# A change to a kernel

A Trainium2 kernel in raw Bass. Each change is traced through the code before it is run; then its result is given, and at the end why.

## The inputs

From the reference program:

~~~python
D_MODEL = 2048
BATCH = 1
SEQ = 512
DEPTH = 1
MIX_W = D_MODEL
ATT_W = MIX_W // 2
HEAD_DIM = 128
N_ATT_HEADS = ATT_W // HEAD_DIM
CONV_W = MIX_W // 4
CONV_TAPS = 3
POOL_W = MIX_W - ATT_W - CONV_W
POOL_WINDOWS = (2, 4, 8, 16)
POOL_GROUP = POOL_W // len(POOL_WINDOWS)
Q_BLOCK = 128
LN_EPS = 1e-5
DEEPNORM_ALPHA = (2 * DEPTH) ** 0.25
DEEPNORM_BETA = (8 * DEPTH) ** -0.25
IN_WIDTHS = (ATT_W, ATT_W, ATT_W, ATT_W, N_ATT_HEADS,
             CONV_W, CONV_W, CONV_W, CONV_W, POOL_W, POOL_W)
IN_W = sum(IN_WIDTHS)
IN_SPLITS = tuple(sum(IN_WIDTHS[:i + 1]) for i in range(len(IN_WIDTHS) - 1))
CHUNK = 64
D_MIX = D_MODEL
ATTN_WIDTH = D_MIX // 2
SSD_WIDTH = D_MIX - ATTN_WIDTH
ATTN_HEAD_DIM = 128
ATTN_Q_HEADS = ATTN_WIDTH // ATTN_HEAD_DIM
ATTN_KV_HEADS = 2
ROPE_THETA = 500000.0
ROPE_PARTIAL_DIV = 4
IDX_HEADS = 16
IDX_HEAD_DIM = 64
IDX_TOPK_MAX = 256
SSD_HEAD_DIM = 64
SSD_HEADS = SSD_WIDTH // SSD_HEAD_DIM
SSD_GROUPS = 4
SSD_STATE = 128
SSD_CONV = 4
def setup_inputs(seed=0):
    out = dict(first_inputs(seed))
    for name, value in second_inputs(seed + 1).items():
        if name != "x":
            out[name + "_2"] = value
    return out
def setup_inputs(seed=0):
    import zlib
    import numpy as np
    out = dict(_drawn_inputs(seed))
    spreads = {}
    factors = {'pool_scale': 4.027, 'conv_b_2': 8.0, 'd_skip_2': 2.692, 'ln_b_2': 5.569}
    for name, (base, spread) in spreads.items():
        noise = np.random.default_rng([zlib.crc32(name.encode()), seed]).standard_normal(out[name].shape)
        drawn = base * np.exp(spread * noise) if base else spread * noise
        out[name] = __import__('jax').numpy.asarray(drawn.astype(out[name].dtype))
    for name, factor in factors.items():
        out[name] = (out[name] * factor).astype(out[name].dtype)
    return out
~~~

## The kernel

This version passes the check below. Parts that the changes do not touch are left out, as marked.

~~~python
from contextlib import ExitStack, contextmanager
import concourse.bass as bass
from concourse import mybir
import numpy as np
P = 128
S = 512
D = 2048
QB = S // P
KT = D // P
UNIT = 1024
UK = UNIT // P
HEADS = 8
SSD_HEADS = 16
GROUPS = 4
# ... lines 15 to 26 left out
T_MISC = T_BACK1 + 16
T_SSD = T_MISC + 1
T_IDX = T_SSD + 6 * GROUPS
T_KV = T_IDX + 8
T_HEAD2 = T_KV + 4
# ... lines 32 to 40 stand in the diff
NPAR = 0
for _name, _n in (("b_f", 1), ("conv_w", 12), ("pool_scale", 4), ("conv_w2", 64), ("conv_b2", 16),
                  ("dt_bias", 1), ("a_log", 1), ("d_skip", 8), ("norm_w", 8), ("inv_count", 16), ("ln1_g", KT), ("ln1_b", KT)):
    PC[_name] = NPAR
    NPAR += _n
class Steps:
    def __init__(self, eng, sem):
        self.eng, self.sem, self.n, self.off = eng, sem, 0, 0
    def __call__(self, ins):
        ins.then_inc(self.sem, 1)
# ... lines 51 to 63 left out
def tile_at(first, n, i=0, per=0):
    return (first + n) // 2 + i * (per // 2), (first + n) % 2
BACK_ORDER = [list(range(12)) + [15, 14, 13, 12], list(range(4)) + list(range(8, 16)) + list(range(4, 8))]
EARLY = 4
def block_kernel(nc, x_t, x_rows, w_fg, stream, params, pool_w, ln1, ln2, rope_idx, rope_qk, out):
    fp32, fp32r = mybir.dt.float32, mybir.dt.float32r
    ACT, ALU, AX = mybir.ActivationFunctionType, mybir.AluOpType, mybir.AxisListType.X
    MULT, ADD, SUB, MIN, MAX = ALU.mult, ALU.add, ALU.subtract, ALU.min, ALU.max
    h_rows = nc.dram_tensor("h_rows", [S, D], fp32, kind="Internal").ap()
    decay_dram = nc.dram_tensor("decay_dram", [2 * SSD_HEADS, S], fp32, kind="Internal").ap()
    cum_dram = nc.dram_tensor("cum_dram", [HEADS, S], fp32, kind="Internal").ap()
    with ExitStack() as ctx:
        def sb(name, shape, dt=fp32):
            return ctx.enter_context(nc.sbuf_tensor(name, shape, dt))
        def sem(name):
            return ctx.enter_context(nc.semaphore(name))
# ... lines 80 to 89 stand in the diff
        gT = sb("gT", [P, S])
        gate = sb("gate", [P, S])
        tmp = sb("tmp", [P, S])
        padded = sb("padded", [P, 16 + S])
# ... lines 94 to 96 left out
        wide = sb("wide", [P, D])
        rope_q = sb("rope_q", [P, 2, S])
        ident = sb("ident", [P, P])
        upper = sb("upper", [P, P])
# ... lines 101 to 104 left out
        cumN = sb("cumN", [P, QB, 16])
        dtN = sb("dtN", [P, QB, 16])
        wN = sb("wN", [P, QB, 16])
        ecumN = sb("ecumN", [P, QB, 16])
        widxN = sb("widxN", [P, QB, 16])
# ... lines 110 to 113 left out
        stats = sb("stats", [P, QB, 4, 6])
        mv = sb("mv", [P, QB, 2])
        rstd = sb("rstd", [P, QB, 2])
# ... lines 117 to 122 stand in the diff
        gamma = probsT[:, :, :].rearrange("p a b -> p (a b)")
        beta = wide[:, :]
        gamma1 = [kT[:, 0, :], kT[:, 1, :], rope_q[:, 0, :], rope_q[:, 1, :]]
        beta1 = [vN[:, 0, :, :].rearrange("p j n -> p (j n)"), vN[:, 1, :, :].rearrange("p j n -> p (j n)"), qT, vT]
        xdt = wide[:, 0:1024].rearrange("p (c f) -> p c f", c=QB)
        states = wide[:, 1024:2048].rearrange("p (c f) -> p c f", c=QB)
# ... lines 129 to 140 stand in the diff
        Z = [[probsT[:, 0, :], probsT[:, 1, :]], [feats[:, 4, :], feats[:, 5, :]]]
        LB = [rope_q[:, 0, :], rope_q[:, 1, :], vN[:, 0, :, :].rearrange("p j n -> p (j n)"), gate[:, :]]
        EB = [probsT[:, 3, :], qT[:, :], kT[:, 0, :], kT[:, 1, :]]
        SQ = [tmp[:, :], probsT[:, 2, :]]
        QI = [probs[:, 0, :], probs[:, 1, :], probs[:, 2, :], probs[:, 3, :], probsT[:, 0, :], probsT[:, 1, :],
              feats[:, 0, :], feats[:, 1, :]]
        RELU = [[tmp, qT, vT], [gT, probsT[:, 2, :], probsT[:, 3, :]]]
        banks = [ctx.enter_context(nc.psum_tensor(f"bank{i}", [P, S], fp32)) for i in range(8)]
        ACC, B, O, M = banks[0:2], banks[2:6], banks[6], banks[7]
# ... lines 150 to 153 left out
        raw_loaded = [sem(f"raw_loaded{s}") for s in range(4)]
        hi_ready, lo_ready, unit_used = sem("hi_ready"), sem("lo_ready"), sem("unit_used")
        acc_taken = sem("acc_taken")
# ... lines 157 to 170 left out
        feat_done = sem("feat_done")
        v_turned, v_ready = sem("v_turned"), sem("v_ready")
        pool_in, pool_done = sem("pool_in"), sem("pool_done")
# ... lines 174 to 180 stand in the diff
        ln1_loaded = [sem(f"ln1_loaded{db}") for db in range(4)]
        decay_kept, decay_loaded = sem("decay_kept"), [sem(f"decay_loaded{r}") for r in range(4)]
        prep_turn, prep_turned = sem("prep_turn"), sem("prep_turned")
        prep_ready, decay_spread = sem("prep_ready"), sem("decay_spread")
        idx_roped, idx_scored, idx_summed = sem("idx_roped"), sem("idx_scored"), sem("idx_summed")
# ... lines 186 to 192 stand in the diff
        @block.sync
        def _(sp):
            def load(m, s):
                sp.dma_start(raw[:, s, :], stream[at(4 * m + s - 2), :, :].rearrange("u p n -> p (u n)"))\
                    .then_inc(raw_loaded[s], 16)
            def load_x(c):
                k0, k1 = X_CUTS[c]
                sp.dma_start(feats[:, k0:k1, :], x_t[:, k0:k1, :]).then_inc(x_loaded[c], 16)
# ... lines 201 to 214 left out
            def load_next(m, s):
                sp.wait_ge(lo_ready, 4 * m + s - 7)
                load(m, s)
            def load_decay(g, of, bufs):
                for r in range(4):
                    row = SSD_HEADS * of + 4 * g + r
                    sp.dma_start(bufs[r], decay_dram[row:row + 1, :].to_broadcast([P, S])).then_inc(decay_loaded[r], 16)
# ... lines 222 to 239 left out
            sp.wait_ge(rows_stored, STORED[1])
        @block.gpsimd
        def _(pool):
# ... lines 243 to 246 left out
            nc.gpsimd.memset(w_hi[:, 0:2, :].bitcast(fp32), 0.0).then_inc(fg_zeroed, 1)
# ... lines 248 to 252 left out
            select(upper[:, :], ALU.is_ge, 0.0, 0, [[1, P]], -1)
            step(nc.gpsimd.memset(last_row[:, :], 0.0))
            select(last_row[:, :], ALU.not_equal, 1.0, -(P - 1), [[0, P]], 1)
            step(nc.gpsimd.memset(padded[:, 0:16], 0.0))
            nc.gpsimd.memset(ones[:, :], 1.0).then_inc(consts, 1)
            def low_part(m, s):
                pool.wait_ge(hi_ready, 4 * m + s - 3)
                nc.gpsimd.tensor_sub(w_lo[:, s, :], raw[:, s, :], w_hi[:, s, :].bitcast(fp32)).then_inc(lo_ready, 1)
            def low_parts(start, end):
# ... lines 262 to 276 stand in the diff
                return nc.tensor.matmul(o, a, b, start=start, stop=stop)
            def turn(o, a):
                k = a.shape[0]
                return nc.tensor.transpose(o, a, ident[0:k, 0:k])
            def project_first():
                pe.wait_ge(first_ready, 2)
                for e in range(KT):
# ... lines 284 to 287 left out
                    hi, lo = w_hi[:, 2 + u, P * k:P * k + P], w_lo[:, 2 + u, P * k:P * k + P]
                    mm(M[:, :], fg_w[:, e, :], planes_hi[:, e, :], e == 0, False)
                    fg_last = mm(M[:, :], fg_w[:, e, :], planes_lo[:, e, :], False, e == KT - 1)
                    if k == UK - 1:
                        fg_last.then_inc(unit_used, 1)
                    mm(ACC[1][:, :], hi, planes_hi[:, e, :], e == 0, False)
                    mm(ACC[1][:, :], hi, planes_lo[:, e, :], False, False)
                    last = mm(ACC[1][:, :], lo, planes_hi[:, e, :], False, e == KT - 1)
                last.then_inc(unit_used, 2)
            def project(tile, acc_before, planes_cut=None, between=None):
                m, p = tile
                if acc_before is not None:
                    pe.wait_ge(acc_taken, acc_before)
                for u in range(2):
                    s = 2 * p + u
                    pe.wait_ge(lo_ready, 4 * m + s - 3)
                    for k in range(UK):
# ... lines 305 to 307 left out
                        hi, lo = w_hi[:, s, P * k:P * k + P], w_lo[:, s, P * k:P * k + P]
                        mm(ACC[p][:, :], hi, planes_hi[:, e, :], e == 0, False)
                        mm(ACC[p][:, :], hi, planes_lo[:, e, :], False, False)
                        last = mm(ACC[p][:, :], lo, planes_hi[:, e, :], False, e == KT - 1)
                    last.then_inc(unit_used, 1)
                    if u == 0 and between is not None:
                        between()
            def project_half(tile, half, acc_before=None):
                m, p = tile
                if acc_before is not None:
                    pe.wait_ge(acc_taken, acc_before)
                tokens = slice(256 * half, 256 * half + 256)
                for u in range(2):
                    s = 2 * p + u
                    if half == 0:
                        pe.wait_ge(lo_ready, 4 * m + s - 3)
                    for k in range(UK):
# ... lines 325 to 327 left out
                        hi, lo = w_hi[:, s, P * k:P * k + P], w_lo[:, s, P * k:P * k + P]
# ... lines 329 to 343 left out
            def head_pv(a, g, dst=O):
                pe.wait_ge(probsT_ready, a + 1)
                for j in range(QB):
                    last = mm(dst[:, P * j:S], vN[:, g, j, :], probsT[:, j, P * j:S], j == 0, j == QB - 1)
                last.then_inc(pv_done, 1)
            def turn_v(dst, src):
                for j in range(QB):
                    last = turn(dst[:, P * j:P * j + P], src[:, P * j:P * j + P])
                last.then_inc(v_turned, 1)
            def turn_head_v(h):
                pe.wait_ge(acc_taken, T_HEAD1 + 4 * h + 3)
                turn_v(M, vT)
            def attn_start1(a):
                pe.wait_ge(acc_taken, T_HEAD1 + 4 * a + 2)
# ... lines 358 to 364 left out
            def turn_cum():
                pe.wait_ge(cum_ready, 1)
                for i in range(QB):
                    last = turn(O[:, 8 * i:8 * i + 8], cumT[0:HEADS, P * i:P * i + P])
                last.then_inc(cum_turned, 1)
# ... lines 370 to 373 left out
            for h in range(1, HEADS):
                a = h - 1
                first = T_HEAD1 + 4 * h
# ... lines 377 to 395 left out
            def pool_window(g):
                pe.wait_ge(pool_in, 4 - g)
                mm(O[:, :], poolw[:, g, :], tmp[:, :]).then_inc(pool_done, 1)
            for n, g in enumerate((3, 2, 1, 0)):
                project(tile_at(T_POOL, 2 * n), T_POOL + 2 * n - 1)
# ... lines 401 to 417 stand in the diff
                            pe.wait_ge(lo_ready, 4 * m + s - 3)
                            for k in range(2):
                                n = 4 * q + 2 * u + k
# ... lines 421 to 441 stand in the diff
            def turn_rows(r):
                pe.wait_ge(rows_scaled, r + 1)
                pe.wait_ge(rest_scaled, r + 1)
                if r == 0:
                    pe.wait_ge(rows_taken, 12)
                if r == 2:
                    pe.wait_ge(rows_taken, 16)
                for b in range(4):
                    if r == 1:
                        pe.wait_ge(planes_ready, 32 + b + 1)
                    if r == 2 and b >= 2:
                        pe.wait_ge(planes_ready, 32 + 4 + b - 1)
                    if r == 3:
                        pe.wait_ge(planes_ready, 32 + 4 + b + 3)
                    for k in range(4):
# ... lines 457 to 463 stand in the diff
            turn_rows(2)
            project_half(tile_at(T_SSD, 0), 0)
            turn_rows(3)
            project_half(tile_at(T_MISC, 0), 1)
            project_half(tile_at(T_SSD, 0), 1)
            def prepare():
                pe.wait_ge(prep_turn, 5)
                srcs = [cumT[:, :]] + [bias[0:SSD_HEADS, k, :] for k in range(4)]
                for k, src in enumerate(srcs):
                    for i in range(QB):
                        c = 64 * k + 16 * i
                        last = turn(M[:, c:c + 16], src[:, P * i:P * i + P])
                last.then_inc(prep_turned, 1)
            def spread_decay():
                pe.wait_ge(prep_ready, 1)
                mm(O[:, 0:64], last_row[:, :], ecumN[:, :, :].rearrange("p c h -> p (c h)")).then_inc(decay_spread, 1)
            def idx_scores(t):
                pe.wait_ge(idx_roped, t + 1)
                for i in range(1, QB):
# ... lines 483 to 485 left out
                    for half in range(2):
                        lanes = slice(64 * half, 64 * half + 64)
                        if t == 0 and SCORES[half][i - 1] is M:
                            pe.wait_ge(ssd_exp, EXP_STEPS * (GROUPS - 1) + 5)
                        mm(SCORES[half][i - 1][:, 0:n], QI[t][lanes, P * i:n], k_idx[lanes, 0:n]).then_inc(idx_scored, 1)
            def ssd_tile(n):
                project(tile_at(T_SSD, n), T_SSD + n - SK - 1)
            def ssd_turn(g):
                xbc = XBC[g % 2]
                pe.wait_ge(silu_done, 4 * g + 4)
                for c in range(QB):
                    chunk = slice(P * c, P * c + P)
                    last = mm(B[0][:, chunk], xbc[:, 0, chunk], xbc[:, 1, chunk])
                last.then_inc(ssd_mm, 1)
                for src, dst in ((0, B[3]), (2, O), (3, M)):
                    if src == 3 and g:
                        pe.wait_ge(ssd_exp, EXP_STEPS * (g - 1) + 5)
                    for c in range(QB):
                        chunk = slice(P * c, P * c + P)
                        last = turn(dst[:, chunk], xbc[:, src, chunk])
                    last.then_inc(ssd_mm, 1)
            def ssd_states(g):
                pe.wait_ge(ssd_vec, VEC_STEPS * g + 3)
                for c in range(QB - 1):
                    dst = (B[3] if c < 2 else O)[:, 256 * (c % 2):256 * (c % 2) + 256]
                    last = mm(dst, vT[:, P * c:P * c + P], states[:, c, :])
                last.then_inc(ssd_mm, 1)
            def ssd_head(g, r):
                pe.wait_ge(ssd_vec, VEC_STEPS * g + 9 + r)
                lanes = slice(64 * (r % 2), 64 * (r % 2) + 64)
                dst, L, E = B[1 + r // 2], LB[r], EB[r]
# ... lines 517 to 562 left out
            pe.wait_ge(acc_taken, T_KV + 4 - SK)
# ... lines 564 to 581 left out
            pe.wait_ge(acc_taken, T_BACK2 - SK)
# ... lines 583 to 585 left out
        def _(act):
            step = Steps(act, act_steps)
            def signal(ins, s, value):
                ins.then_inc(s, 1)
                act.wait_ge(s, value)
            def round_first(u, value):
                act.wait_ge(raw_loaded[2 + u], 16)
                signal(nc.scalar.activation(w_hi[:, 2 + u, :], raw[:, 2 + u, :], ACT.Copy), first_hi, value)
# ... lines 594 to 605 stand in the diff
                signal(nc.scalar.activation(dst, ACC[p][:, :], func), acc_taken, count)
            def take_gate(tile, count):
                take(tile, gate[:, :], count, ACT.Silu)
# ... lines 609 to 617 left out
            def load_cum_row(a):
                act.dma_start(cum_rows, cum_dram[a:a + 1, :].to_broadcast([P, S])).then_inc(cum_loaded, 16)
            def cut_hi(k, value):
                signal(nc.scalar.activation(planes_hi[:, k, :], feats[:, k, :], ACT.Copy), plane_hi, value)
            def cut_early(blk, first):
                act.wait_ge(unit_used, 2 * first - 1)
                act.wait_ge(feat_done, 24 * blk + EARLY)
# ... lines 625 to 642 left out
            act.wait_ge(unit_used, 2)
# ... lines 644 to 708 left out
            def back_and_norm(blk, first, rows_in, after_cut):
                act.wait_ge(unit_used, 2 * first)
                act.wait_ge(feat_done, 16 * blk + 15)
                for n in range(EARLY, KT):
                    if n == KT - 1:
                        turn_round(tile_at(first, 0))
                        turn_round(tile_at(first, 1))
                        act.wait_ge(feat_done, 16 * (blk + 1))
# ... lines 717 to 719 left out
                def load_resid(db):
                    act.dma_start(resid[db % 2][:, :, :],
                                  rows_in[:, S * db:S * db + S].rearrange("(m p) d -> p m d", p=P))\
                        .then_inc(resid_loaded[db % 2], 16)
                if blk:
                    act.wait_ge(rows_stored, STORED[0])
                load_resid(0)
                load_resid(1)
                if blk:
                    for db in range(4):
                        cols = slice(S * db, S * db + S)
                        act.dma_start(gamma1[db][:, :], ln1[0:1, cols].to_broadcast([P, S])).then_inc(ln1_loaded[db], 16)
                        act.dma_start(beta1[db][:, :], ln1[1:2, cols].to_broadcast([P, S])).then_inc(ln1_loaded[db], 16)
                    act.dma_start(gamma, ln2[0:1, :].to_broadcast([P, D])).then_inc(ln_loaded, 16)
                    act.dma_start(beta, ln2[1:2, :].to_broadcast([P, D])).then_inc(ln_loaded, 16)
                for db in range(4):
# ... lines 736 to 744 stand in the diff
                    act.wait_ge(var_ready, n)
                    signal(nc.scalar.activation(rstd[:, r, 0:1], mv[:, r, 1:2], ACT.Sqrt, bias=EPS), root_ready, n)
                def scale_rows(r, part):
                    n = 4 * blk + r + 1
                    act.wait_ge(rstd_ready, n)
# ... lines 750 to 758 stand in the diff
                    for b in range(4):
                        n, bank = 4 * r + b + 1, TURNED[r][b]
                        if b < 2:
                            act.wait_ge(rows_turned, n)
                            for k in range(4):
                                cols, e = bank[:, P * k:P * k + P], 4 * b + k
                                ins = nc.scalar.activation(cols, cols, ACT.Identity,
# ... lines 766 to 773 left out
                def store_z(r):
                    act.wait_ge(rest_scaled, r + 1)
                    act.dma_start(h_rows[P * r:P * r + P, :], row(r)).then_inc(rows_stored, 16)
                if blk == 0:
# ... lines 778 to 784 left out
                    turn_round(tile_at(first, 14))
                    cut_turned(1)
                    turn_round(tile_at(first, 15))
                    root(3)
                    scale_rows(3, half_row(3, 0))
                    cut_turned(2)
                    cut_turned(3)
                    for r in range(QB):
                        store_z(r)
# ... lines 794 to 800 stand in the diff
            back_and_norm(0, T_BACK1, x_rows, {EARLY: lambda: turn_round(tile_at(T_POOL, 7))})
            SK = BACK_TILES
            act.wait_ge(planes_ready, 48)
            turn_round(tile_at(T_MISC, 0))
            take(tile_at(T_MISC, 0), gT[:, :], T_MISC - SK + 1)
            R = [bias[0:SSD_HEADS, k, :] for k in range(4)]
# ... lines 807 to 810 left out
            act.wait_ge(prep_turn, 3)
            step(nc.scalar.activation(R[1], R[1], ACT.Exp))
# ... lines 813 to 842 stand in the diff
            def ssd_root(g):
                act.wait_ge(ssd_mm, MM_STEPS * g + 10)
                n = EXP_STEPS * g + 5
                signal(nc.scalar.activation(gT[:, :], M[:, :], ACT.Ln, bias=EPS, scale=1.0 / 256), ssd_exp, n)
# ... lines 847 to 857 left out
            for it in range(GROUPS + 1):
                for k in range(6):
                    ssd_tile(it, k)
# ... lines 861 to 867 stand in the diff
            turn_round(t)
            act.dma_start(rope_q[:, :, :], rope_qk).then_inc(rope_q_loaded, 16)
            ssd_root(GROUPS - 1)
            act.wait_ge(feat_done, 16 + 2 * GROUPS)
            take(t, QI[6], T_IDX - SK + 7)
            t = tile_at(T_IDX, 7)
            turn_round(t)
            take(t, QI[7], T_IDX - SK + 8)
# ... lines 876 to 893 left out
            def head_tiles2(h):
# ... lines 895 to 907 left out
                act.wait_ge(feat_done, 16 + 2 * GROUPS + h)
# ... lines 909 to 915 left out
        def _(dve):
            V = nc.vector
            step = Steps(dve, dve_steps)
            def signal(ins, s, value):
                ins.then_inc(s, 1)
                dve.wait_ge(s, value)
            def stt(o, a, scalar, b, op0, op1):
                return V.scalar_tensor_tensor(out=o, in0=a, scalar=scalar, in1=b, op0=op0, op1=op1)
            def waited():
                dve.sem_inc(waits_passed, 1)
            def col(name, i=0):
                return par[:, at(PC[name] + i)]
# ... lines 928 to 1011 left out
            def conv_mixer(j):
                dve.wait_ge(acc_taken, T_CONV + 4 * j + 4)
# ... lines 1014 to 1026 left out
            for n, g in enumerate((3, 2, 1, 0)):
# ... lines 1028 to 1030 left out
                dve.wait_ge(acc_taken, T_POOL + 2 * n + 2)
                src = padded
                for lev in range(g + 1):
                    dst = bufs[lev % 2]
                    sh = 1 << lev
                    step(V.tensor_add(dst[:, 16:16 + S], src[:, 16:16 + S], src[:, 16 - sh:16 - sh + S]))
                    src = dst
# ... lines 1038 to 1044 left out
            def back_and_norm(blk, first):
                def take_rows(db, r):
                    signal(stt(feats[:, 4 * r + db, :], resid[db % 2][:, r, :], ALPHA, BACK_SETS[blk][db % 2][r][:, :],
                               MULT, ADD), rows_taken, 16 * blk + 4 * db + r + 1)
                    step(V.bn_stats(stats[:, r, db, :], feats[:, 4 * r + db, :]))
                def scales(r):
                    n = 4 * blk + r + 1
                    dve.wait_ge(root_ready, n)
                    step(V.reciprocal(rstd[:, r, 0:1], rstd[:, r, 0:1]))
# ... lines 1054 to 1066 stand in the diff
                    else:
                        dve.wait_ge(unit_used, 2 * (first + 16))
                    take_rows(3, r)
                    signal(V.bn_aggr(mv[:, r, :], stats[:, r, :, :]), var_ready, 4 * blk + r + 1)
                def scale_rest(r):
                    part = half_row(r, 1)
                    signal(V.tensor_scalar(part, part, rstd[:, r, 0:1], rstd[:, r, 1:2], MULT, ADD), rest_scaled, r + 1)
                def scale_turned(r):
                    for b in (2, 3):
                        dve.wait_ge(rows_turned, 4 * r + b + 1)
                        for k in range(4):
                            cols, e = TURNED[r][b][:, P * k:P * k + P], 4 * b + k
                            ins = V.tensor_scalar(cols, cols, col("ln1_g", e), col("ln1_b", e), MULT, ADD)
# ... lines 1080 to 1088 left out
                def finish_resid(db):
                    dve.wait_ge(resid_loaded[db % 2], 16 * (2 * blk + db // 2 + 1))
                    if blk:
                        x = resid[db % 2][:, :, :]
                        dve.wait_ge(ln1_loaded[db], 32)
                        step(V.tensor_mul(x, x, gamma1[db][:, :].unsqueeze(1).to_broadcast([P, QB, S])))
                        step(V.tensor_add(x, x, beta1[db][:, :].unsqueeze(1).to_broadcast([P, QB, S])))
                for db in range(3):
                    finish_resid(db)
                    dve.wait_ge(unit_used, 2 * (first + 4 * db + 4))
# ... lines 1099 to 1122 left out
                else:
                    dve.wait_ge(ln_loaded, 32)
# ... lines 1125 to 1129 left out
            SK = BACK_TILES
            def rope(dst, src, lanes, table, mask, ins_signal, value, scratch):
# ... lines 1132 to 1135 left out
                ins = V.tensor_add(dst[0:lanes, :], dst[0:lanes, :], scratch[0:lanes, :])
# ... lines 1137 to 1142 left out
            R = [bias[0:SSD_HEADS, k, :] for k in range(4)]
            dve.wait_ge(acc_taken, T_MISC - SK + 1)
# ... lines 1145 to 1154 left out
            for c in range(QB):
                chunk = slice(P * c, P * c + P)
                step(V.tensor_tensor_scan(cumT[:, chunk], R[2][:, chunk], R[1][:, chunk], 0.0, MULT, ADD))
            for c in range(QB):
                chunk, end = slice(P * c, P * c + P), P * c + P - 1
                ins = V.tensor_scalar(R[1][:, chunk], cumT[:, chunk], -1.0, cumT[:, end:end + 1], MULT, ADD)
                if c < QB - 1:
                    step(ins)
                else:
# ... lines 1164 to 1197 stand in the diff
                signal(V.tensor_copy(vT[:, :], B[3][:, :]), ssd_vec, vv0 + 1)
                for t, src in ((0, O), (1, M)):
                    dve.wait_ge(ssd_mm, mm0 + 3 + t)
                    for col_of, dst in ((dtN, xdt), (wN, states)):
                        for h in range(2):
                            d = dst[:, :, P * t + 64 * h:P * t + 64 * h + 64]
                            x = src[:, :].rearrange("p (c f) -> p c f", c=QB)[:, :, 64 * h:64 * h + 64]
                            ins = V.tensor_mul(d, x, col_of[:, :, at(4 * g + 2 * t + h)].to_broadcast([P, QB, 64]))
                            if col_of is wN and h:
                                signal(ins, ssd_vec, vv0 + 2 + t)
                            else:
                                step(ins)
            def segments(g, r, value):
                dve.wait_ge(decay_loaded[r], 32 * (g + 1))
                for c in range(QB):
                    cols = LB[r][:, P * c:P * c + P]
                    ins = V.tensor_scalar(cols, cols, cumN[:, c, at(4 * g + r)], 0.0, SUB, MIN)
                    if c < QB - 1:
                        step(ins)
                    else:
                        signal(ins, ssd_vec, VEC_STEPS * g + value)
            def operands(g, r, value):
                dve.wait_ge(ssd_exp, EXP_STEPS * g + r + 1)
                L, E = LB[r], EB[r]
                step(V.tensor_mul(L, L, B[0][:, :]))
                signal(V.tensor_mul(E, E, XBC[g % 2][:, 1, :]), ssd_vec, VEC_STEPS * g + value)
            def ssd_carry(g):
                dve.wait_ge(ssd_mm, MM_STEPS * g + 5)
                step(V.tensor_copy(states[:, 1, :], B[3][:, 0:256]))
                for c in (1, 2):
                    new, old = states[:, c + 1, :], states[:, c, :]
                    dec = chunk_decay[:, c, at(4 * g, 4)].unsqueeze(2).to_broadcast([P, 4, 64])
                    step(V.tensor_mul(new.rearrange("p (h f) -> p h f", h=4), old.rearrange("p (h f) -> p h f", h=4), dec))
                    ins = V.tensor_add(new, new, (B[3][:, 256:512] if c == 1 else O[:, 0:256]))
                    if c == 1:
                        step(ins)
                    else:
                        signal(ins, ssd_vec, VEC_STEPS * g + 4)
            def ssd_gated(g):
                dve.wait_ge(ssd_mm, MM_STEPS * g + 9)
                dve.wait_ge(acc_taken, T_SSD - SK + 6 * g + 6)
                for t in range(2):
                    sq, z = SQ[t], Z[g % 2][t]
                    step(stt(sq, XBC[g % 2][:, 2 + t, :], col("d_skip", 2 * g + t), B[1 + t][:, :], MULT, ADD))
                    step(V.tensor_mul(z, z, sq))
                    ins = V.tensor_mul(sq, z, z)
                    if t:
                        signal(ins, ssd_vec, VEC_STEPS * g + 13)
                    else:
                        step(ins)
            def ssd_normed(g):
                dve.wait_ge(ssd_exp, EXP_STEPS * g + 6)
# ... lines 1250 to 1290 stand in the diff
            def sum_scores(t):
                for i in range(1, QB):
                    for half in range(2):
# ... lines 1294 to 1296 left out
                        relu, wi = RELU[half][i - 1][:, 0:w], widxN[:, i, 2 * t + half:2 * t + half + 1]
                        if t == 0 and half == 0:
                            ins = V.tensor_scalar(bias[:, i, 0:w], relu, wi, None, MULT)
                        else:
                            ins = stt(bias[:, i, 0:w], relu, wi, bias[:, i, 0:w], MULT, ADD)
                        signal(ins, idx_summed, n)
            def rope_q_idx(t):
                dve.wait_ge(acc_taken, T_IDX - SK + t + 1)
# ... lines 1305 to 1328 left out
            dve.wait_ge(acc_taken, T_KV - SK + 2)
            rope(kT[:, 0, :], kT[:, 0, :], P, rope_q, swap16, None, 0, padded[:, 16:16 + S])
            rope(kT[:, 1, :], kT[:, 1, :], P, rope_q, swap16, k_roped, 1, padded[:, 16:16 + S])
            def rope_head(h):
                dve.wait_ge(acc_taken, T_HEAD2 - SK + 2 * h + 1)
# ... lines 1334 to 1414 left out
    put("conv_w2", np.stack([a["conv_w_2"][0][:, c:c + P] for c in xbc_tiles]).transpose(2, 0, 1).reshape(P, 64))
    put("conv_b2", np.stack([a["conv_b_2"][0][c:c + P] for c in xbc_tiles]).T)
# ... lines 1417 to 1443 left out
~~~

## The check

Each version is built for the chip and then run in the instruction-level simulator with its race detector on. The run must end, and the outputs must be finite and agree with the reference within bounds. A version can fail by a data race, a semaphore race, a deadlock, NaN or inf, wrong values, a read of memory that it has not written, or a refusal by the build. The simulator fills memory that was never written with NaN and refuses most reads of bytes that still belong to an earlier tile. The race detector takes semaphore waits and drains, with what follows from them, as order. Queue order serves between TensorE's matmuls and transposes, except in the row-tile case below; on another engine it does not order a compute instruction's write after an earlier compute instruction's read, whatever the distance. It also counts as data races, when nothing orders them, two engines on one PSUM bank and 32-partition quadrant, reads included; two matmuls from different row tiles of one tiling mode into one bank and quadrant; and two Pool instructions in which different Q7 cores both read or both write the same 16 partitions, the cores being counted from each operand's start partition. A wait on an engine's compute instruction covers its earlier compute instructions. Most reads of SBUF or PSUM bytes last written under another tensor's name are refused, padding included.

## Change 1, to the kernel above

~~~diff
--- before.py
+++ after.py
@@ -32,9 +32,11 @@
 T_BACK2 = T_HEAD2 + 2 * HEADS
 T_END = T_BACK2 + 16
 ROUNDS = T_END // 2
-NORM_CUTS = [(0, 1024, 1536, D)] * (QB - 1) + [(0, 640, 1344, D)]
 HALF = D // 2
-STORED = [16 * QB, 16 * QB + 16 * 3 * QB]
+NORM_CUTS = [(0, 1024, D)] * (QB - 1) + [(0, 1024, 1536, D)]
+STORED = [16 * QB, 16 * QB + 16 * (2 * QB + 1)]
+LAST_ORDER = [6, 4, 7, 5]
+ROW_UNITS = [[4, 5, 6, 7], [2, 3, 4, 6, 7, 5]]
 BACK_TILES = 16
 X_CUTS = [(0, 2), (2, 4), (4, 8), (8, 12), (12, KT)]
 PC = {}
@@ -80,10 +82,13 @@
         planes_hi = sb("planes_hi", [P, KT, S], fp32r)
         planes_lo = sb("planes_lo", [P, KT, S], fp32r)
         feats = sb("feats", [P, KT, S])
+        raw_at = nc.sbuf_base
         raw = sb("raw", [P, 4, UNIT])
         w_hi = sb("w_hi", [P, 4, UNIT], fp32r)
         w_lo = sb("w_lo", [P, 4, UNIT], fp32r)
+        kT_at = nc.sbuf_base
         kT = sb("kT", [P, 2, S])
+        vN_at = nc.sbuf_base
         vN = sb("vN", [P, 2, QB, P])
         qT = sb("qT", [P, S])
         vT = sb("vT", [P, S])
@@ -117,6 +122,10 @@
         top8 = sb("top8", [P, QB, 8])
         ea = sb("ea", [SSD_HEADS, 1])
         table_of = sb("table_of", [P, 1])
+        late_hi = [nc.alloc_sbuf_tensor_at("late_hi0", [P, UNIT], fp32r, offset=kT_at),
+                   nc.alloc_sbuf_tensor_at("late_hi1", [P, UNIT], fp32r, offset=vN_at)]
+        late_lo = [nc.alloc_sbuf_tensor_at("late_lo0", [P, UNIT], fp32r, offset=raw_at + 2 * 4 * UNIT),
+                   nc.alloc_sbuf_tensor_at("late_lo1", [P, UNIT], fp32r, offset=raw_at + 3 * 4 * UNIT)]
         causal = rope_q[:, 1, :]
         cum_rows = rope_q[:, 0, :]
         poolw = probsT[:, 0, :].rearrange("p (g d) -> p g d", g=4)
@@ -129,12 +138,12 @@
         resid = [bias, probs]
         fg_raw = vN[:, 0, 0, :].rearrange("p (k c) -> p k c", k=KT)
         fg_w = w_hi[:, 0:2, :].rearrange("p s (k c) -> p (s k) c", c=P)
-        def norm_part(r, i):
-            return feats[:, 4 * r:4 * r + 4, :].rearrange("p a b -> p (a b)")[:, NORM_CUTS[r][i]:NORM_CUTS[r][i + 1]]
         def row(r):
             return feats[:, 4 * r:4 * r + 4, :].rearrange("p a b -> p (a b)")
         def half_row(r, i):
             return row(r)[:, HALF * i:HALF * i + HALF]
+        def norm_part(r, i):
+            return row(r)[:, NORM_CUTS[r][i]:NORM_CUTS[r][i + 1]]
         rope_i = feats[:, 6:8, :]
         k_idx = vN[:, 1, :, :].rearrange("p j n -> p (j n)")
         XBC = [probs, feats]
@@ -174,7 +183,7 @@
         resid_loaded = [sem("resid_loaded0"), sem("resid_loaded1")]
         ln_loaded, rows_taken = sem("ln_loaded"), sem("rows_taken")
         var_ready, root_ready, rstd_ready = sem("var_ready"), sem("root_ready"), sem("rstd_ready")
-        rows_scaled, rows_normed = sem("rows_scaled"), sem("rows_normed")
+        rows_scaled = sem("rows_scaled")
         rest_normed, rows_summed = sem("rest_normed"), sem("rows_summed")
         rows_turned, rows_stored = sem("rows_turned"), sem("rows_stored")
         rest_scaled, act_scaled, bank_scaled = sem("rest_scaled"), sem("act_scaled"), sem("bank_scaled")
@@ -186,7 +195,7 @@
         relu_done = sem("relu_done")
         keys_found, keys_taken = sem("keys_found"), sem("keys_taken")
         k_roped, q_roped = sem("k_roped"), sem("q_roped")
-        conv_done, silu_done = sem("conv_done"), sem("silu_done")
+        silu_done = sem("silu_done")
         ssd_mm, ssd_vec, ssd_exp = sem("ssd_mm"), sem("ssd_vec"), sem("ssd_exp")
         MM_STEPS, VEC_STEPS, EXP_STEPS = 10, 13, 6
         block = ctx.enter_context(nc.Block())
@@ -262,15 +271,14 @@
                 with pool.Fori(start, end) as m:
                     for s in range(4):
                         low_part(m, s)
-            def norm_rows2():
-                pool.wait_ge(ln_loaded, 32)
-                for r in range(QB):
-                    part = norm_part(r, 0)
-                    pool.wait_ge(rows_scaled, QB + r + 1)
-                    step(nc.gpsimd.tensor_mul(part, part, gamma[:, 0:NORM_CUTS[r][1]]))
-                    nc.gpsimd.tensor_add(part, part, beta[:, 0:NORM_CUTS[r][1]]).then_inc(rows_normed, 1)
-            low_parts(1, ROUNDS)
-            norm_rows2()
+            low_parts(1, ROUNDS - 1)
+            for n, v in enumerate(LAST_ORDER):
+                pool.wait_ge(hi_ready, 4 * (ROUNDS - 1) - 3 + n)
+                if v >= 6:
+                    ins = nc.gpsimd.tensor_sub(late_lo[v - 6][:, :], raw[:, v - 4, :], late_hi[v - 6][:, :].bitcast(fp32))
+                else:
+                    ins = nc.gpsimd.tensor_sub(w_lo[:, v - 4, :], raw[:, v - 4, :], w_hi[:, v - 4, :].bitcast(fp32))
+                ins.then_inc(lo_ready, 1)
         @block.tensor
         def _(pe):
             def mm(o, a, b, start=True, stop=True):
@@ -401,17 +409,20 @@
                 if n:
                     pool_window(g + 1)
                 project(tile_at(T_POOL, 2 * n + 1), T_POOL + 2 * n)
-            def back_products(blk, db, n, s, k, r):
+            def back_products(blk, db, n, s, k, r, end):
                 e, rows, o = BACK_ORDER[blk][n], slice(P * r, P * r + P), BACK_SETS[blk][db % 2][r][:, :]
-                hi, lo = w_hi[:, s, S * k:S * k + S], w_lo[:, s, S * k:S * k + S]
+                if blk and db == 3 and n >= 12:
+                    hi, lo = late_hi[n // 2 - 6][:, S * k:S * k + S], late_lo[n // 2 - 6][:, S * k:S * k + S]
+                else:
+                    hi, lo = w_hi[:, s, S * k:S * k + S], w_lo[:, s, S * k:S * k + S]
                 mm(o, planes_hi[:, e, rows], hi, n == 0, False)
                 mm(o, planes_hi[:, e, rows], lo, False, False)
-                return mm(o, planes_lo[:, e, rows], hi, False, n == KT - 1)
+                return mm(o, planes_lo[:, e, rows], hi, False, end)
             def project_back(blk, first, after_unit, after_row_block):
                 for db in range(4):
                     if db >= 2:
                         pe.wait_ge(rows_taken, 16 * blk + 4 * (db - 1))
-                    for q in range(4 if db < 3 else 2):
+                    for q in range(4 if db < 3 else (2, 1)[blk]):
                         m, p = tile_at(first, 4 * db + q)
                         for u in range(2):
                             s = 2 * p + u
@@ -421,21 +432,21 @@
                                 if db == 0:
                                     pe.wait_ge(planes_ready, (16 if blk == 0 else 48) + n + 1)
                                 for r in range(QB):
-                                    last = back_products(blk, db, n, s, k, r)
+                                    last = back_products(blk, db, n, s, k, r, n == KT - 1)
                             last.then_inc(unit_used, 1)
                             if db == 0 and 2 * q + u in after_unit:
                                 after_unit[2 * q + u]()
                 for r in range(QB):
-                    for v in range(4):
-                        m, p = tile_at(first, 14 + v // 2)
+                    for v in ROW_UNITS[blk]:
+                        m, p = tile_at(first, 12 + v // 2)
                         s = 2 * p + v % 2
                         if r == 0:
-                            pe.wait_ge(lo_ready, 4 * m + s - 3)
+                            pe.wait_ge(lo_ready, 4 * m - 3 + (LAST_ORDER.index(v) if blk and v >= 4 else s))
                         for k in range(2):
-                            last = back_products(blk, 3, 8 + 2 * v + k, s, k, r)
+                            last = back_products(blk, 3, 2 * v + k, s, k, r, v == ROW_UNITS[blk][-1] and k == 1)
                         if r == QB - 1:
                             last.then_inc(unit_used, 1)
-                        elif v == 3:
+                        elif v == ROW_UNITS[blk][-1]:
                             last.then_inc(rows_summed, 1)
                         if (r, v) in after_row_block:
                             after_row_block[r, v]()
@@ -457,7 +468,7 @@
                         last = turn(TURNED[r][b][:, P * k:P * k + P], feats[:, 4 * r + b, P * k:P * k + P])
                     last.then_inc(rows_turned, 1)
             project_back(0, T_BACK1, {0: lambda: pool_window(0)},
-                         {(2, 0): lambda: turn_rows(0), (3, 2): lambda: turn_rows(1)})
+                         {(2, 4): lambda: turn_rows(0), (3, 6): lambda: turn_rows(1)})
             SK = BACK_TILES
             pe.wait_ge(rows_taken, 14)
             project_half(tile_at(T_MISC, 0), 0, T_MISC - SK - 1)
@@ -594,12 +605,17 @@
             def round_unit(m, s):
                 act.wait_ge(unit_used, 4 * m + s - 3)
                 act.wait_ge(raw_loaded[s], 16 * m if s < 2 else 16 * (m + 1))
-                signal(nc.scalar.activation(w_hi[:, s, :], raw[:, s, :], ACT.Copy), hi_ready, 4 * m + s - 3)
-            def turn_round(tile, end=False):
+                value = 4 * m - 3 + (LAST_ORDER.index(s + 4) if isinstance(m, int) and m == ROUNDS - 1 else s)
+                signal(nc.scalar.activation(w_hi[:, s, :], raw[:, s, :], ACT.Copy), hi_ready, value)
+            def round_late(v, n):
+                act.wait_ge(raw_loaded[v - 4], 16 * ROUNDS)
+                act.wait_ge(rows_taken, 16 + 8)
+                signal(nc.scalar.activation(late_hi[v - 6][:, :], raw[:, v - 4, :], ACT.Copy), hi_ready,
+                       4 * (ROUNDS - 1) - 3 + n)
+            def turn_round(tile):
                 m, p = tile
-                if not end:
-                    for u in range(2):
-                        round_unit(m + 1, 2 * p + u)
+                for u in range(2):
+                    round_unit(m + 1, 2 * p + u)
             def take(tile, dst, count, func=ACT.Copy):
                 m, p = tile
                 act.wait_ge(unit_used, 4 * m + 2 * p + 2)
@@ -736,9 +752,15 @@
                     if db in (1, 2):
                         act.wait_ge(rows_taken, 16 * blk + 4 * db)
                         load_resid(db + 1)
-                    for q in ((2, 3), range(4), range(4), (0, 1))[db]:
-                        t = tile_at(first, 4 * db + q)
-                        turn_round(t, end=t[0] + 1 >= ROUNDS)
+                    if blk and db == 3:
+                        for n, v in enumerate(LAST_ORDER):
+                            if v >= 6:
+                                round_late(v, n)
+                            else:
+                                round_unit(ROUNDS - 1, v - 4)
+                    else:
+                        for q in ((2, 3), range(4), range(4), (0, 1))[db]:
+                            turn_round(tile_at(first, 4 * db + q))
                 load_table(ACT.Sqrt)
                 def root(r):
                     n = 4 * blk + r + 1
@@ -750,9 +772,8 @@
                     signal(nc.scalar.activation(part, part, ACT.Identity, bias=rstd[:, r, 1:2], scale=rstd[:, r, 0:1]),
                            rows_scaled, n)
                 def store_rows(r):
-                    for i, ready, value in ((1, rest_normed, 2 * r + 1), (0, rows_normed, r + 1),
-                                            (2, rest_normed, 2 * r + 2)):
-                        act.wait_ge(ready, value)
+                    for i in range(len(NORM_CUTS[r]) - 1):
+                        act.wait_ge(rest_normed, 2 * r + i + 1)
                         act.dma_start(out[P * r:P * r + P, NORM_CUTS[r][i]:NORM_CUTS[r][i + 1]], norm_part(r, i))\
                             .then_inc(rows_stored, 16)
                 def cut_turned(r):
@@ -794,7 +815,6 @@
                 else:
                     for r in range(QB):
                         root(r)
-                        scale_rows(r, norm_part(r, 0))
                         if r:
                             store_rows(r - 1)
                     store_rows(QB - 1)
@@ -813,30 +833,30 @@
             signal(nc.scalar.activation(R[2], cumT[:, :], ACT.Exp), prep_turn, 4)
             act.dma_start(decay_dram[0:SSD_HEADS, :], cumT[:, :]).then_inc(decay_kept, 16)
             act.dma_start(decay_dram[SSD_HEADS:2 * SSD_HEADS, :], R[2]).then_inc(decay_kept, 16)
+            def ssd_silu(it, k):
+                act.wait_ge(acc_taken, T_SSD - SK + 6 * it + k + 1)
+                xbc = XBC[it % 2][:, k, :]
+                signal(nc.scalar.activation(xbc, xbc, ACT.Silu), silu_done, 4 * it + k + 1)
             def ssd_tile(it, k):
                 n = 6 * it + k
-                t = tile_at(T_SSD, n)
-                turn_round(t)
+                m, p = tile_at(T_SSD, n)
+                round_unit(m + 1, 2 * p)
+                if it < GROUPS and 1 <= k <= 4:
+                    ssd_silu(it, k - 1)
+                round_unit(m + 1, 2 * p + 1)
                 if k == 0 and it >= 2:
                     ssd_root(it - 2)
                 if it == GROUPS:
                     if k == 0:
                         act.wait_ge(feat_done, 16 + 2 * (it - 1))
-                    take(t, QI[k], T_SSD - SK + n + 1)
-                    return
-                if k < 4:
-                    if 4 * it + k:
-                        act.wait_ge(conv_done, 4 * it + k)
-                    take(t, padded[:, 16:16 + S], T_SSD - SK + n + 1)
-                    act.wait_ge(conv_done, 4 * it + k + 1)
-                    xbc = XBC[it % 2][:, k, :]
-                    signal(nc.scalar.activation(xbc, xbc, ACT.Silu), silu_done, 4 * it + k + 1)
-                else:
+                    take((m, p), QI[k], T_SSD - SK + n + 1)
+                elif k >= 4:
                     if it >= 2:
                         act.wait_ge(feat_done, 16 + 2 * (it - 1))
                     if it == 1:
                         act.wait_ge(rows_stored, STORED[0])
-                    take(t, Z[it % 2][k - 4], T_SSD - SK + n + 1, ACT.Silu)
+                    act.wait_ge(acc_taken, T_SSD - SK + n)
+                    take((m, p), Z[it % 2][k - 4], T_SSD - SK + n + 1, ACT.Silu)
             def ssd_exps(g, r):
                 act.wait_ge(ssd_vec, VEC_STEPS * g + 5 + r)
                 signal(nc.scalar.activation(LB[r], LB[r], ACT.Exp), ssd_exp, EXP_STEPS * g + r + 1)
@@ -861,7 +881,7 @@
                     if it == 1 and k == 0:
                         act.wait_ge(rows_stored, STORED[0])
                         act.dma_start(rope_i, rope_idx).then_inc(rope_i_loaded, 16)
-                    if it and k == 1:
+                    if it and k == 2:
                         for r in range(4):
                             ssd_exps(it - 1, r)
             t = tile_at(T_IDX, 6)
@@ -1054,13 +1074,12 @@
                     signal(V.tensor_scalar(rstd[:, r, 1:2], mv[:, r, 0:1], rstd[:, r, 0:1], -1.0, MULT, MULT),
                            rstd_ready, n)
                 def norm_rows(r):
-                    c = NORM_CUTS[r][1]
-                    rest = row(r)[:, c:D]
-                    step(stt(rest, rest, mv[:, r, 0:1], gamma[:, c:D], SUB, MULT))
-                    for i in (1, 2):
+                    for i in range(len(NORM_CUTS[r]) - 1):
+                        c0, c1 = NORM_CUTS[r][i], NORM_CUTS[r][i + 1]
                         part = norm_part(r, i)
-                        signal(stt(part, part, rstd[:, r, 0:1], beta[:, NORM_CUTS[r][i]:NORM_CUTS[r][i + 1]], MULT, ADD),
-                               rest_normed, 2 * r + i)
+                        step(stt(part, part, mv[:, r, 0:1], gamma[:, c0:c1], SUB, MULT))
+                        signal(stt(part, part, rstd[:, r, 0:1], beta[:, c0:c1], MULT, ADD),
+                               rest_normed, 2 * r + i + 1)
                 def row_done(r):
                     if r < QB - 1:
                         dve.wait_ge(rows_summed, (QB - 1) * blk + r + 1)
@@ -1164,34 +1183,33 @@
                     signal(ins, prep_turn, 3)
             dve.wait_ge(prep_turn, 4)
             signal(V.tensor_mul(R[1], R[1], R[0]), prep_turn, 5)
-            dve.wait_ge(prep_turned, 1)
-            for k, dst in enumerate((cumN, dtN, wN, ecumN, widxN)):
-                ins = V.tensor_copy(dst[:, :, :], M[:, 64 * k:64 * k + 64].rearrange("p (c h) -> p c h", c=QB))
-                if k < 4:
-                    step(ins)
-                else:
-                    signal(ins, prep_ready, 1)
+            def take_prepared():
+                dve.wait_ge(prep_turned, 1)
+                for k, dst in enumerate((cumN, dtN, wN, ecumN, widxN)):
+                    ins = V.tensor_copy(dst[:, :, :], M[:, 64 * k:64 * k + 64].rearrange("p (c h) -> p c h", c=QB))
+                    if k < 4:
+                        step(ins)
+                    else:
+                        signal(ins, prep_ready, 1)
             def take_decay():
                 dve.wait_ge(decay_spread, 1)
                 step(V.tensor_copy(chunk_decay[:, :, :], O[:, 0:64].rearrange("p (c h) -> p c h", c=QB)))
             def conv_tile(n):
                 it, k = divmod(n, 6)
-                if it < GROUPS and k >= 4:
-                    return
-                dve.wait_ge(acc_taken, T_SSD - SK + n + 1)
                 if it == GROUPS:
+                    dve.wait_ge(acc_taken, T_SSD - SK + n + 1)
                     rope(QI[k], QI[k], P, rope_i, swap8, idx_roped, k + 1, padded[:, 16:16 + S])
                     return
-                if k < 4:
-                    dst = XBC[it % 2][:, k, :]
-                    ch = 4 * it + k
-                    step(V.tensor_scalar(dst, padded[:, 16:16 + S], col("conv_w2", 4 * ch + 3), col("conv_b2", ch), MULT, ADD))
-                    for c in (2, 1, 0):
-                        ins = stt(dst, padded[:, 13 + c:13 + c + S], col("conv_w2", 4 * ch + c), dst, MULT, ADD)
-                        if c:
-                            step(ins)
-                        else:
-                            signal(ins, conv_done, 4 * it + k + 1)
+                dve.wait_ge(unit_used, 2 * (T_SSD + n) + 2)
+                dve.wait_ge(acc_taken, T_SSD - SK + n)
+                src, dst, ch = ACC[(T_SSD + n) % 2], XBC[it % 2][:, k, :], 4 * it + k
+                step(V.tensor_scalar(dst, src[:, :], col("conv_w2", 4 * ch + 3), col("conv_b2", ch), MULT, ADD))
+                for back in (1, 2, 3):
+                    ins = stt(dst[:, back:S], src[:, 0:S - back], col("conv_w2", 4 * ch + 3 - back), dst[:, back:S], MULT, ADD)
+                    if back < 3:
+                        step(ins)
+                    else:
+                        signal(ins, acc_taken, T_SSD - SK + n + 1)
             def ssd_rows(g):
                 mm0, vv0 = MM_STEPS * g, VEC_STEPS * g
                 dve.wait_ge(ssd_mm, mm0 + 2)
@@ -1250,41 +1268,43 @@
                 for t in range(2):
                     signal(stt(feats[:, HEADS + 2 * g + t, :], Z[g % 2][t], col("norm_w", 2 * g + t), gT[:, :],
                                MULT, MULT), feat_done, 17 + 2 * g + t)
-            for it in range(GROUPS + 1):
+            conv_tile(0)
+            take_prepared()
+            conv_tile(1)
+            conv_tile(2)
+            take_decay()
+            conv_tile(3)
+            for it in range(1, GROUPS + 1):
                 g = it - 1
                 if it >= 2:
                     ssd_gated(it - 2)
-                if it >= 1:
-                    conv_tile(6 * it - 1)
+                else:
+                    dve.wait_ge(rows_stored, STORED[0])
+                if it < GROUPS:
+                    conv_tile(6 * it)
                 if it >= 2:
                     ssd_normed(it - 2)
-                if it >= 1:
-                    ssd_rows(g)
-                    scores = B[0][:, :].rearrange("p (c n) -> p c n", c=QB)
-                    step(V.tensor_mul(scores, scores, upper[:, :].unsqueeze(1).to_broadcast([P, QB, P])))
-                if it == 1:
-                    dve.wait_ge(rows_stored, STORED[0])
-                conv_tile(6 * it)
-                if it >= 1:
-                    ssd_carry(g)
-                    for r in range(4):
-                        segments(g, r, 5 + r)
+                ssd_rows(g)
+                scores = B[0][:, :].rearrange("p (c n) -> p c n", c=QB)
+                step(V.tensor_mul(scores, scores, upper[:, :].unsqueeze(1).to_broadcast([P, QB, P])))
+                if it == GROUPS:
+                    conv_tile(6 * it)
                 conv_tile(6 * it + 1)
+                ssd_carry(g)
+                for r in range(4):
+                    segments(g, r, 5 + r)
                 if it == 1:
                     dve.wait_ge(rope_i_loaded, 16)
                     rope(k_idx, k_idx, 64, rope_i, swap8, None, 0, bias[:, 0, :])
                     step(V.tensor_copy(k_idx[64:128, :], k_idx[0:64, :]))
                 conv_tile(6 * it + 2)
-                if it == 0:
-                    take_decay()
-                if it >= 1:
-                    operands(g, 0, 9)
-                    operands(g, 1, 10)
+                operands(g, 0, 9)
+                operands(g, 1, 10)
                 conv_tile(6 * it + 3)
-                if it >= 1:
-                    operands(g, 2, 11)
-                    operands(g, 3, 12)
-                conv_tile(6 * it + 4)
+                operands(g, 2, 11)
+                operands(g, 3, 12)
+                if it == GROUPS:
+                    conv_tile(6 * it + 4)
             ssd_gated(GROUPS - 1)
             conv_tile(6 * GROUPS + 5)
             ssd_normed(GROUPS - 1)
~~~

### Trace

1. The hunks in order.
   - Constants: NORM_CUTS, STORED, LAST_ORDER, ROW_UNITS.
   - SBUF: late_hi over kT and vN, late_lo over raw slots 2 and 3.
   - `norm_part` is moved. rows_normed and conv_done are dropped.
   - Pool: `norm_rows2` is removed and the last round is unrolled in LAST_ORDER.
   - PE: back_products takes `end` and the late operands; the last column block uses ROW_UNITS; callback keys are renumbered.
   - ACT: round_unit's value, round_late, the db 3 branch, store_rows, no scale_rows in blk 1, ssd_silu, ssd_tile, and exps at k == 2.
   - DVE: norm_rows, take_prepared, a conv that reads ACC and increments acc_taken, and a reordered SSD loop.

2. Tile numbers. T_BACK2 = T_BACK1+16+1+24+8+4+16 = T_BACK1+69, so the two have opposite parity. `ROUNDS = T_END // 2` must cover the last tile, so T_BACK2 is even and T_BACK1 odd. Write R = ROUNDS-1. Block 1's tiles 12 and 13 are in round R-1 and tiles 14 and 15 in round R. Units v = 0..3 sit in slots 0..3 of R-1, and v = 4..7 belong to R.

3. Does hi_ready stay in sequence? The last value of round R-1 is 4(R-1)+3-3 = 4R-4. Block 1's db 2 turns tiles 8..11, which rounds R-2 and R-1, so every earlier unit is made. Then `for n, v in enumerate(LAST_ORDER)` gives v=6: 4R-3, v=4: 4R-3+1, v=7: 4R-1, v=5: 4R. round_unit computes the same through `LAST_ORDER.index(s + 4)`. Pool's Fori now ends at R-1 and then waits 4R-3+n in the same order. PE waits lo_ready `4 * m - 3 + LAST_ORDER.index(v)`: v=4 at 4R-2, v=6 at 4R-3, v=7 at 4R-1, v=5 at 4R. These agree.

4. Are slots 0 and 1 free when v=4 and v=5 are rounded? round_unit(R,0) waits unit_used 4R-3 and round_unit(R,1) waits 4R-2. These are v=0 and v=1, and `range((2, 1)[blk])` consumes exactly those before the row loop. Units 2 and 3 stay in slots 2 and 3 for all rows, and nothing rewrites those w slots. The later unit_used increments come in order 2,3,4,6,7,5, but DVE's last wait is the total, 2*(first+16). No cycle arises here.

5. Who else owns the late_hi bytes? kT and vN are each 1024 fp32 per partition, equal to UNIT fp32r. In block 1 they hold gamma1[0..1] and beta1[0..1], read by finish_resid(0) and finish_resid(1). `act.wait_ge(rows_taken, 16 + 8)` is met by take_rows(db 1, r 3), issued on DVE after both, and a wait on an engine's compute instruction covers its earlier compute instructions. The gamma DMAs landed before those reads through `ln1_loaded`. PE is allowed db 0 and db 1 without any late unit, so that wait cannot cycle.

6. late_lo and raw. The offset raw_at + 2*4*UNIT bytes is exactly slot 2. Pool's v=6 subtract reads raw slot 2 (written as raw by DMA) and writes late_lo[0] at the same addresses, element on element. ACT's read of raw precedes through hi_ready. The last load of that slot is round R, awaited as `16 * ROUNDS`. No later instruction names raw slots 2 or 3. Every late operand is written whole under its own name before PE's lo_ready wait. Operands are fp32r, written by ACT and Pool, and all are in SBUF. The name rule closes.

7. Products. Row-loop n = 2v+k: v=6 selects late_hi[0], v=7 late_hi[1]. Block 1 covers n 0..3 early, then 4..7, 8, 9, 12..15, 10, 11, so each n occurs once. `start` falls on n=0 and `end` on v=5, k=1. Block 0: v 4..7 gives n 8..15, with tiles 14 and 15 as before. Keys (2,4) and (3,6) are the old (2,0) and (3,2). rows_summed follows the row's last v.

8. Norm. Rows 0..2 signal rest_normed 1..6; row 3 signals 7, 8, 9. store_rows waits 2r+i+1, matching. Nine stores plus four earlier give 64+144 = 208 = STORED[1]. The formula is (x-mean)*gamma*rstd+beta, with rstd[:, r, 0:1] set by DVE itself; the ln_loaded wait on DVE is kept. ACT and Pool no longer touch these rows, so the removed waits have nothing left to guard.

9. Conv values. The old code used shift 3-c with weight 4ch+c. The new one uses shift `back` with weight 4ch+3-back, writing dst[:, back:S] only; the skipped head met zeros before. Each stt has one PSUM input, which the Trainium skill's PSUM page permits for VectorE (at most one).

10. Does acc_taken with two incrementers race? Let base = T_SSD-SK. DVE tile n waits `acc_taken` base+n and then increments. ACT for k=4 waits base+4 after DVE's k=3, and its k=5 waits base+5. DVE's n=6 waits base+6. Tiles 24 on follow ACT's own tile 23. Every increment is ordered after the previous one, so each value has a single source. PE's tile n waits base+n-1, the end of tile n-2, so it cannot enter a bank DVE is reading. DVE waits unit_used 2(T_SSD+n)+2 before reading. The bank question closes.

11. XBC reuse. conv(6it) now sits between gated(it-2) and normed(it-2). gated waits ssd_mm 10g+9, past ssd_turn, and its own reads are stepped; normed does not read XBC. For it=1, feats is guarded by `dve.wait_ge(rows_stored, STORED[0])` placed before conv_tile(6). ACT's silu follows acc_taken, PE follows silu_done, and DVE's operands follow ssd_exp, after that group's silu on ACT.

12. Could the new order deadlock? The PE loop order is left out, so requirements are compared. Previously tile 6it+3 needed take 6it+1, hence conv 6it and rows(g); now it needs conv 6it+1, also after rows(g). Tile 6it+4 needed conv 6it+1 after carry and segments; now it needs conv 6it+2, also after them. Tile 6it+5 now needs conv 6it+3 after operands 0 and 1, hence ssd_exps; those run on ACT after k=2 and need segments only, so no further PE work. ssd_root(it-2) needs the sum after gated, which still precedes conv(6it). silu(it,0) stalls only the second unit for tile 6it+3, while PE can finish tile 6it+2.

13. One requirement is stricter: take_decay precedes conv_tile(3), which now raises acc_taken itself, so tile 5 needs spread_decay before it, where formerly only tile 6 did. PE's position of spread_decay is in the left-out lines; it is not guessed. The spread itself needs only prep_ready, which follows conv_tile(0). prepare must still precede tile 3, as before.

14. it = GROUPS: rope of QI[1] moves before carry. It waits ACT's take at k=1, issued before exps at k=2, and that take needs only tile 25. No cycle appears. padded is no longer written by the SSD tiles' takes, so its rope scratch use has fewer rivals.

15. Weighing: no printed line yields a fault. The riskiest access is ACT's write of late_hi over gamma1 and beta1, closed by `act.wait_ge(rows_taken, 16 + 8)`. The remaining doubt is a hang through the unseen place of spread_decay, and the overlaid allocations. The forecast is a pass.

Verdict before the run: it passes the check (chance of passing: 83 in 100).

### Result

The version passed the check. It also gave the right result on a Trainium2 chip.

## Why change 1 passed

A near version deadlocked:

~~~text
DeadlockException: Deadlock detected!
simulate(): machine quiescent with 36 timeline(s) still parked — deadlock:
  core 0 I-11114: parked on SemWait { wait: SyncWait { sync_type: semaphore, id: 173, ant_name: Some("idx_roped"), wait_mode: sem_ge_imm, wait_value: Some(2), wait_reg: None }, receive_overhead_ns: 11 }
  core 0 I-238: parked on SemWait { wait: SyncWait { sync_type: semaphore, id: 105, ant_name: Some("lo_ready"), wait_mode: sem_ge_imm, wait_value: Some(203), wait_reg: None }, receive_overhead_ns: 0 }
[cut]
~~~

From that version to this one:

~~~diff
--- before.py
+++ after.py
@@ -1288,4 +1288,6 @@
                 scores = B[0][:, :].rearrange("p (c n) -> p c n", c=QB)
                 step(V.tensor_mul(scores, scores, upper[:, :].unsqueeze(1).to_broadcast([P, QB, P])))
+                if it == GROUPS:
+                    conv_tile(6 * it)
                 conv_tile(6 * it + 1)
                 ssd_carry(g)
~~~

The easiest place to break is the reordered DVE loop. Its first call is now guarded by `if it < GROUPS:`, so tile 24, the first index-query tile, needs its own call. `if it == GROUPS:` with `conv_tile(6 * it)` supplies it, after `ssd_rows(g)` and before `conv_tile(6 * it + 1)`.

`conv_tile(n)` for `it == GROUPS` calls `rope(..., idx_roped, k + 1, ...)`. Tile 24 must therefore raise `idx_roped` to 1 and tile 25 to 2. PE counts the same way in `pe.wait_ge(idx_roped, t + 1)`.

The near version lacks exactly those two lines. Tile 25 then makes the first increment while value 2 is expected, which fits `idx_roped` parked at `wait_value: Some(2)`. Likely it is the DVE's own wait inside `rope`, whose signalling line is left out, or PE's wait for t = 1. The message names neither engine, and the `lo_ready` 203 waiter is likely downstream.

The deciding rule comes from the code: a `sem_ge` wait with an absolute value, made by an engine right behind its own increment, needs every earlier increment when no other engine raises the semaphore. The other new orders hold as well: `acc_taken` is handed between DVE and ACT by waits on the previous value, and `act.wait_ge(rows_taken, 16 + 8)` protects `gamma1` and `beta1`.

The trace in hindsight. Steps 5, 10 and 12 carried the forecast: 16+4+3+1 = 24 is db 1, r 3 in `rows_taken`; each `acc_taken` value has one ordered source; and the new loop order adds no cycle visible in the printed lines. Step 14 looked at the last trip but tested only where QI[1]'s rope moved and its take. It never counted that tile 24 is still roped under the new guard, the point on which the near version hung. Step 13 rested on the left-out place of `spread_decay`, and step 12 compared requirements without the PE loop. The pass settles both for this version, and the overlaid allocations named in step 15. Step 2's evenness was inferred, since part of the tile constants is left out.

To carry over. When a loop is reordered and a call is put behind a trip condition, list which call runs for each tile on the first and last trips, and match the count of increments to the absolute values waited for.
